# Two-layer network: gated long convolution, latent attention, expert-choice mixture-of-experts, final norm

A Trainium2 kernel in Tile, and a series of changes to it. Each change is traced through the code, then its result is given.

The kernel keeps the 512 x 1024 activations in `x_sb` and runs a gated long-convolution layer and a latent-attention layer, each followed by an expert-choice mixture of 16 experts, and then the final norm. In the attention loop, step i computes `scores(i)`, later steps transpose the probabilities with `probs_T`, and `values` finishes a head into `oT`, which `op1.part` multiplies by split output weights. A `Router` folds four chunks of 128 tokens into each expert's 64 largest probabilities inside the tile `cand`, and `moe` turns the 64th into a threshold. Large tiles share 17 slots of tag "S", quarter-size tiles share 13 of tag "t2", and matmul outputs share eight PSUM banks. Semaphores are generated from the tile accesses in code order, and a tile waits for a slot at its first write.

## The inputs

The reference program's inputs, by name, type and shape:

~~~text
x: float32 [1, 512, 1024]
c: float32 [1, 1024]
positions: int32 [1, 512]
ada_w: float32 [2, 1024, 6144]
ada_b: float32 [2, 6144]
norm_mix_g: float32 [2, 1024]
norm_ffn_g: float32 [2, 1024]
hy_w_in: float32 [1, 1024, 3072]
hy_b_in: float32 [1, 3072]
hy_conv_w: float32 [1, 3, 3072]
hy_conv_b: float32 [1, 3072]
hy_f_w1: float32 [1, 33, 64]
hy_f_b1: float32 [1, 64]
hy_f_w2: float32 [1, 64, 64]
hy_f_b2: float32 [1, 64]
hy_f_w3: float32 [1, 64, 2048]
hy_f_freq: float32 [1, 64]
hy_f_bias: float32 [1, 1, 1024]
hy_w_out: float32 [1, 1024, 1024]
hy_b_out: float32 [1, 1024]
mla_w_in: float32 [1, 1024, 448]
mla_q_norm_g: float32 [1, 256]
mla_w_qb: float32 [1, 256, 1536]
mla_kv_norm_g: float32 [1, 128]
mla_w_kvb: float32 [1, 128, 2048]
mla_w_out: float32 [1, 1024, 1024]
moe_w_router: float32 [2, 1024, 16]
moe_w_gate: float32 [2, 16, 1024, 1024]
moe_w_up: float32 [2, 16, 1024, 1024]
moe_w_down: float32 [2, 16, 1024, 1024]
final_norm_g: float32 [1024]
~~~

## The kernel

This version passes the check below. Parts that the changes do not touch are left out, as marked.

~~~python
import math
from contextlib import ExitStack
import concourse.bass as bass
import concourse.tile as tile
from concourse import mybir
from concourse.masks import make_identity
FT = mybir.dt.float32
FR = mybir.dt.float32r
BF16 = mybir.dt.bfloat16
I32 = mybir.dt.int32
U32 = mybir.dt.uint32
AF = mybir.ActivationFunctionType
OP = mybir.AluOpType
AX = mybir.AxisListType
P = 128
D = 1024
T = 512
NC = T // P
KD = D // P
HL = 512
EPS = 1e-6
NE = 16
CAP = 64
FF = 1024
HEADS = 8
SM_SCALE = 1.0 / math.sqrt(192.0)
TWO_PI = 2.0 * math.pi
MAGIC = 12582912.0
PI_A = 6.28125
PI_B = TWO_PI - PI_A
def build(tc, ins, out, dbg=None):
    nc = tc.nc
    ctx = ExitStack()
    with ctx:
        _build(ctx, tc, nc, ins, out, dbg)
def _build(ctx, tc, nc, I, out, dbg):
    V, S, G, TE = nc.vector, nc.scalar, nc.gpsimd, nc.tensor
    per = ctx.enter_context(tc.tile_pool(name="per", bufs=1))
    big = ctx.enter_context(tc.tile_pool(name="big", bufs=17))
    med = ctx.enter_context(tc.tile_pool(name="med", bufs=4))
    t2p = ctx.enter_context(tc.tile_pool(name="t2p", bufs=13))
    sm = ctx.enter_context(tc.tile_pool(name="sm", bufs=1))
    psp = ctx.enter_context(tc.tile_pool(name="psp", bufs=8, space=bass.MemoryType.PSUM))
    def slot(shape, name, dt=FT):
        return big.tile(shape, dt, name=name, tag="S")
    def t2(name, shape=None, dt=FT):
        return t2p.tile(shape or [P, HL], dt, name=name, tag="t2")
    def t4(shape, name):
        return med.tile(shape, FT, name=name, tag="t4")
    def bank(name="bk"):
        return psp.tile([P, HL], FT, name=name, tag="bk")
    def tap(name, ap):
        if dbg and name in dbg:
            nc.sync.dma_start(dbg[name], ap)
    def dram(name):
        return I[name]
    TT = V.tensor_tensor
    load = nc.sync.dma_start
    def split(hi, lo, src):
        S.copy(hi, src)
        TT(lo, src, hi.bitcast(FT), op=OP.subtract)
    def mm3(ps, terms):
        n = len(terms)
        for i, (ah, al, bh, bl) in enumerate(terms):
            TE.matmul(ps, ah, bh, start=(i == 0), stop=False)
            TE.matmul(ps, ah, bl, start=False, stop=False)
            TE.matmul(ps, al, bh, start=False, stop=(i == n - 1))
    def dview(name):
        return dram(name)[0].rearrange("(p o) -> p o", o=1)
    zf = t2("zf")
    load(zf[0:33, :], dram("k_zf"))
    wf = sm.tile([64, 3, 64], FT, name="wf")
    load(wf[0:33, 0, :], dram("hy_f_w1")[0])
    fb = sm.tile([P, 3], FT, name="fb")
# ... lines 75 to 94 left out
    def ada_load(l, g, k):
        w_v = dram("ada_w")[l].rearrange("(k p) n -> p k n", p=P)
        w = slot([P, 2048], "ada_w")
        load(w, w_v[:, k, g * 2048:(g + 1) * 2048])
        ada_q.append((l, g, k, w))
    dl = slot([P, D], "dl")
    load(dl, dram("k_delta").rearrange("(o n) -> o n", o=1).to_broadcast([P, D]))
    tq = sm.tile([P, 4], FT, name="tq")
    load(tq, dram("k_tq"))
    ada_load(0, 0, 0)
    fbias = per.tile([P, D], FT, name="fbias", tag="gbc")
    load(fbias[0:1], dram("hy_f_bias")[0])
    x_sb = per.tile([P, NC, D], FT, name="x_sb")
# ... lines 108 to 111 left out
    pos_i = sm.tile([4, P], I32, name="pos_i")
# ... lines 113 to 122 left out
    wrs = per.tile([P, 2, KD, NE], FT, name="wrs")
    ivf = sm.tile([P, 32], FT, name="ivf")
    Cm, Sm, IC, IS = (dft[:, i] for i in range(4))
    def late_loads():
        load(dft[:, 2:4], dram("k_dft")[2:4].rearrange("s r q m -> q s r m"))
        for l in range(2):
            load(wrs[:, l], dram("moe_w_router")[l].rearrange("(k p) e -> p k e", p=P))
        load(ivf, dram("k_invf").rearrange("(o n) -> o n", o=1).to_broadcast([P, 32]))
    ident = per.tile([P, P], FT, name="ident")
    make_identity(nc, ident)
    half = per.tile([P, NC], FT, name="half")
    V.memset(half, -0.5)
    iota1 = per.tile([P, CAP], FT, name="iota1")
    G.iota(iota1, pattern=[[1, CAP]], base=1, channel_multiplier=0, allow_small_or_imprecise_dtypes=True)
    ones = per.tile([P, P], FT, name="ones")
    V.memset(ones, 1.0)
    ones_b = per.tile([P, P], BF16, name="ones_b")
    V.memset(ones_b, 1.0)
    tri0 = t2("tri0", [P, P])
    G.iota(tri0, pattern=[[1, P]], base=0, channel_multiplier=-1, allow_small_or_imprecise_dtypes=True)
    tri_b = per.tile([P, P], BF16, name="tri_b")
    V.tensor_scalar(tri_b, tri0, 0.0, None, op0=OP.is_ge)
    sel16 = per.tile([P, NE], FT, name="sel16")
    V.tensor_copy(sel16, ident[:, 0:NE])
    for j in range(1, 4):
        V.tensor_add(sel16, sel16, ident[:, 32 * j:32 * j + NE])
    cols1 = per.tile([P, 120], FT, name="cols1")
    cols2 = per.tile([P, 43], FT, name="cols2")
    ab = per.tile([P, 96], FT, name="ab")
    pos_c = per.tile([P, NC], FT, name="pos_c")
    b_in = cols1[:, 0:24]
# ... lines 154 to 157 left out
    gq = cols2[:, 40:42]
    gkv = cols2[:, 42:43]
    csr = per.tile([P, KD, 32], FT, name="csr")
    mods = {}
    def ada_step():
        l, g, k, w = ada_q.pop(0)
        if k == 0:
            ada_acc[l, g] = bank("ada")
        acc = ada_acc[l, g]
        for j in range(4):
            TE.matmul(acc[32 * j:32 * j + 32, :], csr[:, k, :], w[:, j * HL:(j + 1) * HL],
                      start=(k == 0), stop=(k == KD - 1))
        if k == KD - 1:
            row = t2("adarow")
            S.copy(row, acc)
            return lambda: ada_cols(l, g, row)
        return None
    def ada_cols(l, g, row):
        pt = bank("adat")
        for i in range(4):
            TE.transpose(pt[:, i * P:(i + 1) * P], row[:, i * P:(i + 1) * P], ident)
        col = per.tile([P, 4, 4], FT, name=f"mod{l}{g}")
        o = l * 48 + g * 16
        V.tensor_add(col, pt.rearrange("p (i j x) -> p j i x", i=4, x=32)[:, :, :, 0],
                     ab[:, o:o + 16].rearrange("p (j i) -> p j i", i=4))
        mods[l, g] = col.rearrange("p j i -> p (j i)")
    def bcast_cols(col8):
        dst = per.tile([P, D], FT, name="gbc", tag="gbc")
        for h in range(2):
            pb = bank("bc")
            for i in range(4):
                k = h * 4 + i
                dg = sm.tile([P, P], FT, name="dgp", tag="dgp", bufs=2)
                V.tensor_scalar(dg, ident, col8[:, k:k + 1], None, op0=OP.mult)
                TE.matmul(pb[:, i * P:(i + 1) * P], ones, dg, start=True, stop=True)
            S.copy(dst[:, h * HL:(h + 1) * HL], pb)
        return dst
    def scale_cols(col8, g, name):
        a = per.tile([P, KD], FT, name=name)
        V.scalar_tensor_tensor(a, col8, 1.0, g, op0=OP.add, op1=OP.mult)
        return a
    def rstd_of(src, n, width, name, late=False):
        ss = sm.tile([P, n], FT, name=name + "_ss")
        for c in range(n):
            scr = t2("scr").bitcast(BF16)
            S.activation(scr[:, 0:width], src(c), AF.Square, accum_out=ss[:, c:c + 1])
        def fin():
            r = sm.tile([P, n], FT, name=name + "_r")
            V.tensor_scalar(r, ss, 1.0 / width, EPS, op0=OP.mult, op1=OP.add)
            G.tensor_tensor(r, r, half[:, 0:n], op=OP.pow)
            return r
        return fin if late else fin()
    def diags(r, n):
        dg = t2("dg", [P, 4, P])
        for c in range(n):
            V.tensor_scalar(dg[:, c, :], ident, r[:, c:c + 1], None, op0=OP.mult)
        return dg
    def normed(r):
        xh = [slot([P, 2, D], "xh") for _ in range(2)]
        for c in range(NC):
            S.activation(xh[c // 2][:, c % 2, :], x_sb[:, c, :], AF.Copy, scale=r[:, c:c + 1])
        return xh
    def normed_T(xh):
        xT = [slot([P, 4, T], "xhT") for _ in range(2)]
        for k in range(KD):
            pt = bank("hmt")
            for c in range(NC):
                TE.transpose(pt[:, c * P:(c + 1) * P], xh[c // 2][:, c % 2, k * P:(k + 1) * P], ident)
            (V.tensor_copy if k % 2 else S.copy)(xT[k // 4][:, k % 4, :], pt)
        return xT
# ... lines 228 to 253 left out
    def f_layer(lhsT, rhs, i, n, dst):
        pb = bank("f")
        TE.matmul(pb[0:n, :], lhsT, rhs, start=True, stop=True)
        ang = t2("fang")
        V.tensor_scalar(ang[0:n], pb[0:n, :], fb[0:n, i:i + 1], fb[0:n, 2:3], op0=OP.add, op1=OP.mult)
        red = t2("fred")
        reduce_angle(red[0:n], ang[0:n], 0.0)
        S.activation(dst[0:n], red[0:n], AF.Sin)
    region = ExitStack()
    ET = mybir.EngineType
# ... lines 264 to 282 left out
    def decay(r):
        decs[r] = t4([P, D], "dec")
        S.activation(decs[r], dl, AF.Exp, scale=tq[:, r:r + 1])
# ... lines 286 to 318 left out
    w1b = per.tile([P, 24], FT, name="w1b")
    edge = per.tile([P, 24, 2], FT, name="edge")
# ... lines 321 to 326 left out
    NQ = 4
    QW = D // NQ
# ... lines 329 to 341 left out
    Ks = []
    def filter_chunk(ch, late=False):
        h, o = divmod(ch * P, HL)
        sl = slice(o, o + P)
# ... lines 346 to 369 left out
    PRE = 4
    win_v = dram("hy_w_in")[0].rearrange("(k p) n -> p k n", p=P)
    todo = [(0, g, k) for k in range(KD) for g in (1, 2)] + [(1, 0, k) for k in range(KD)]
    def ada_more(n):
        for _ in range(n):
            if todo:
                ada_load(*todo.pop(0))
    def fill(n):
        for _ in range(n):
            if fins:
                fins.pop(0)()
            if ada_q:
                f = ada_step()
                if f:
                    fins.append(f)
    raws = {}
    order = [(2, 0), (1, 0), (0, 0), (2, 1), (1, 1), (0, 1), (2, 2), (1, 2), (2, 3), (1, 3), (0, 2), (0, 3)]
    def fetch_raw(n):
        while len(raws) < min(n, len(order)):
            o, q = order[len(raws)]
            w = slot([P, KD, QW], "win")
            load(w, win_v[:, :, o * D + q * QW:o * D + (q + 1) * QW])
            raws[o, q] = w
    def split_unit(o, q, i):
        ws = slot([P, 2, KD, P], "wsp", FR)
        src = raws[o, q][:, :, i * P:(i + 1) * P]
        S.copy(ws[:, 0], src)
        G.tensor_tensor(ws[:, 1], src, ws[:, 0].bitcast(FT), op=OP.subtract)
        return ws
    def conv_chunk(ws, cc, dst):
        pb = bank("u")
        mm3(pb, [(ws[:, 0, k], ws[:, 1, k], *hm(k)) for k in range(KD)])
        S.activation(dst, pb, AF.Identity, bias=w1b[:, cc:cc + 1], scale=cw[1][:, cc:cc + 1])
        V.scalar_tensor_tensor(dst[:, 1:T], pb[:, 0:T - 1], cw[0][:, cc:cc + 1], dst[:, 1:T], op0=OP.mult, op1=OP.add)
        V.scalar_tensor_tensor(dst[:, 0:T - 1], pb[:, 1:T], cw[2][:, cc:cc + 1], dst[:, 0:T - 1], op0=OP.mult, op1=OP.add)
        V.tensor_add(dst[:, 0:T:T - 1], dst[:, 0:T:T - 1], edge[:, cc, :])
    def z_T(z):
        pz = bank("pz")
        zv = z.rearrange("p (q r) -> p r q", r=4)
        for r in range(4):
            TE.transpose(pz[:, r * P:(r + 1) * P], zv[:, r, :], ident)
        zt = t2("zt", [P, 4, P])
        S.copy(zt.rearrange("p r n -> p (r n)"), pz)
        return zt
    def z_dft(ch, zt):
# ... lines 415 to 422 left out
        K = Ks[ch // 2][:, ch % 2]
# ... lines 424 to 443 left out
    def inverse(ch, Gz, x0):
        if ch % 2 == 0:
            yTs.append(slot([P, 2, 2, T], "yT", FR))
        py = bank("py")
        for r in range(4):
            for g, M in ((0, IC), (1, IS)):
                TE.matmul(py[:, r * P:(r + 1) * P], Gz[:, r, g], M[:, r, :], start=(g == 0), stop=(g == 1))
        xv = x0.rearrange("p (q r) -> p r q", r=4)
        TT(xv, py.rearrange("p (r q) -> p r q", r=4), xv, op=OP.mult)
        split(yTs[ch // 2][:, ch % 2, 0], yTs[ch // 2][:, ch % 2, 1], x0)
    def add_gated(c, h, pb, g1bc):
        sl = slice(h * HL, (h + 1) * HL)
        tm = t2("tm")
        V.tensor_mul(tm, pb, g1bc[:, sl])
        V.tensor_add(x_sb[:, c, sl], x_sb[:, c, sl], tm)
    class OutProj:
        def __init__(self, w_dram, lhs, lo_eng):
            self.w_v = w_dram.rearrange("(k p) n -> p k n", p=P)
            self.raw, self.ws, self.lhs, self.lo = [], [], lhs, lo_eng
            self.pb = {}
        def fetch(self):
            a = len(self.raw)
            w = slot([P, 2, D], "wo")
            load(w, self.w_v[:, 2 * a:2 * a + 2, :])
            self.raw.append(w)
        def split(self):
            w = self.raw[len(self.ws)]
            h, lo = slot([P, 2, D], "woh", FR), slot([P, 2, D], "wol", FR)
            for i in range(2):
                S.copy(h[:, i], w[:, i])
                (TT if i else self.lo)(lo[:, i], w[:, i], h[:, i].bitcast(FT), op=OP.subtract)
            self.ws.append((h, lo))
        def part(self, c, h, a):
            if (c, h) not in self.pb:
                self.pb[c, h] = bank("po")
            pb = self.pb[c, h]
            wh, wl = self.ws[a]
            cs_, hs_ = slice(c * P, (c + 1) * P), slice(h * HL, (h + 1) * HL)
            for i in range(2):
                k = 2 * a + i
                ah, al = (t[:, cs_] for t in self.lhs(k))
                TE.matmul(pb, ah, wh[:, i, hs_], start=(k == 0), stop=False)
                TE.matmul(pb, ah, wl[:, i, hs_], start=False, stop=False)
                TE.matmul(pb, al, wh[:, i, hs_], start=False, stop=(k == KD - 1))
    CH = [(c, h) for c in range(NC) for h in range(2)]
    class WeightStream:
        def __init__(self, l):
            self.items = [(l, n, e, a) for e in range(NE) for n in ("moe_w_gate", "moe_w_up", "moe_w_down") for a in range(4)]
            self.tiles = []
        def fetch(self, n):
            while len(self.tiles) < min(n, len(self.items)):
                l, name, e, a = self.items[len(self.tiles)]
                src = dram(name)[l, e].rearrange("(k p) n -> p k n", p=P)
                if (e, name) == (NE - 1, "moe_w_down"):
                    w = slot([P, 4, HL], "w")
                    k0 = 4 * (a % 2)
                    load(w, src[:, k0:k0 + 4, (a // 2) * HL:(a // 2 + 1) * HL])
                else:
                    w = slot([P, 2, FF], "w")
                    load(w, src[:, 2 * a:2 * a + 2, :])
                self.tiles.append(w)
        def get(self, e, m):
            self.fetch((e * 3 + m + 1) * 4)
            ts = self.tiles[(e * 3 + m) * 4:(e * 3 + m) * 4 + 4]
            if (e, m) == (NE - 1, 2):
                return lambda k, h: ts[2 * h + k // 4][:, k % 4, :]
            return lambda k, h: ts[k // 2][:, k % 2, h * HL:(h + 1) * HL]
    def moe_prep(l, A2, B2):
        wra = t2("wra", [P, KD, 32])
        V.memset(wra, 0.0)
        TT(wra[:, :, 0:NE], wrs[:, l], A2[:, :, None].to_broadcast([P, KD, NE]), op=OP.mult)
        B2r = t4([P, KD, P], "B2r")
        V.tensor_copy(B2r, B2[:, :, None].to_broadcast([P, KD, P]))
        pbz = bank("rb")
        for k in range(KD):
            TE.matmul(pbz[:, 0:NE], B2r[:, k, :], wrs[:, l, k, :], start=(k == 0), stop=(k == KD - 1))
        rb = sm.tile([P, NE], FT, name="rbias")
        V.tensor_copy(rb, pbz[:, 0:NE])
        return wra, rb
    class Router:
        def __init__(self, l, A2, B2):
            self.l, self.A2, self.B2 = l, A2, B2
            self.wra, self.rb = moe_prep(l, A2, B2)
            self.ss = sm.tile([P, NC, 2], FT, name="xss")
            self.r = sm.tile([P, NC], FT, name="xn_r")
            self.lg = sm.tile([P, NC, NE], FT, name="lgt")
            self.cand, self.sorts = None, []
        def half(self, c, h):
            scr = t2("scr").bitcast(BF16)
            S.activation(scr[:, 0:HL], x_sb[:, c, h * HL:(h + 1) * HL], AF.Square, scale=1.0 / 32.0,
                         accum_out=self.ss[:, c, h:h + 1])
        def chunk(self, c):
            ss, r, lg = self.ss, self.r[:, c:c + 1], self.lg[:, c, :]
            if self.cand is None:
                self.cand = t2("cand")
                self.top = self.cand[0:NE, HL - CAP:HL]
            xT = t4([P, KD, P], "x1T")
            for kh in range(2):
                pt = bank("x1t")
                for i in range(4):
                    k = kh * 4 + i
                    TE.transpose(pt[:, i * P:(i + 1) * P], x_sb[:, c, k * P:(k + 1) * P], ident)
                (V.tensor_copy if kh else S.copy)(xT[:, 4 * kh:4 * kh + 4, :], pt.rearrange("p (i q) -> p i q", i=4))
            V.scalar_tensor_tensor(r, ss[:, c, 0:1], EPS, ss[:, c, 1:2], op0=OP.add, op1=OP.add)
            G.tensor_tensor(r, r, half[:, 0:1], op=OP.pow)
            pl = bank("lg")
            for rr in range(2):
                for j in range(4):
                    TE.matmul(pl[32 * j:32 * j + 32, 0:P], self.wra[:, rr * 4 + j, :], xT[:, rr * 4 + j, :],
                              start=(rr == 0), stop=(rr == 1))
            part = t2("lpart", [P, P])
            V.tensor_copy(part, pl[:, 0:P])
            TE.matmul(pl[:, P:P + NE], part, sel16, start=True, stop=True)
            V.scalar_tensor_tensor(lg, pl[:, P:P + NE], r, self.rb, op0=OP.mult, op1=OP.add)
            mx = sm.tile([P, 3], FT, name="lmx", tag="lmx", bufs=2)
            V.tensor_reduce(out=mx[:, 0:1], in_=lg, op=OP.max, axis=AX.X)
            V.tensor_scalar(mx[:, 0:1], mx[:, 0:1], -1.0, None, op0=OP.mult)
            S.activation(lg, lg, AF.Exp, bias=mx[:, 0:1], accum_out=mx[:, 1:2])
            V.reciprocal(mx[:, 2:3], mx[:, 1:2])
            V.tensor_scalar(lg, lg, mx[:, 2:3], None, op0=OP.mult)
            TE.transpose(pl[0:NE, 2 * P:3 * P], lg, ident)
            o = (0, P, 2 * P + CAP, 0)[c]
            n = CAP if c else 0
            cand = self.cand[0:NE, o:o + n + P]
            V.tensor_copy(cand[:, n:], pl[0:NE, 2 * P:3 * P])
            o = (P, 2 * P + CAP, 0, HL - CAP)[c]
            self.sorts.append((self.cand[0:NE, o:o + CAP], cand))
        def sort(self):
            dst, cand = self.sorts.pop(0)
            for i in range(0, CAP, 8):
                V.max(out=dst[:, i:i + 8], in_=cand)
                if i + 8 < CAP:
                    V.match_replace(out=cand, in_to_replace=dst[:, i:i + 8], in_values=cand, imm_value=-1.0)
    def moe(rt, g2, ws, early, on_half, on_chunk):
        A2, B2, r, lg = rt.A2, rt.B2, rt.r, rt.lg
        pf = bank("pf")
        TE.transpose(pf[:, HL - NE:HL], rt.top[:, CAP - 1:CAP].to_broadcast([NE, P]), ident[0:NE, 0:NE])
        thr = pf[:, None, HL - NE:HL].to_broadcast([P, NC, NE])
        m2 = sm.tile([P, 2, NC, NE], BF16, name="m2")
        TT(m2[:, 0], lg, thr, op=OP.is_gt)
        TT(m2[:, 1], lg, thr, op=OP.is_equal)
        pv = pf[:, 0:2 * NC * NE].rearrange("p (s c e) -> p s c e", s=2, c=NC)
        TE.matmul(pv, tri_b, m2, start=True, stop=False)
        for c in range(1, NC):
            TE.matmul(pv[:, :, c:], ones_b, m2[:, :, 0:NC - c], start=False, stop=False)
        for c in range(NC):
            TE.matmul(pv[:, 1], ones_b, m2[:, 0, c:c + 1].to_broadcast([P, NC, NE]), start=False, stop=(c == NC - 1))
        sv2 = sm.tile([P, 2, NC, NE], FT, name="sv2")
        V.tensor_mul(sv2, pv, m2)
        sv = sv2[:, 0]
        V.tensor_add(sv, sv, sv2[:, 1])
        gb, acc = [], []
        xt = [x_sb[:, 2 * i:2 * i + 2] for i in range(2)]
        def hots(dst, pr, f):
            for e in range(2):
                for c in range(NC):
                    V.tensor_scalar(dst[:, c, e, :], iota1, sv[:, c, 2 * pr + e:2 * pr + e + 1], f(c, 2 * pr + e),
                                    op0=OP.is_equal, op1=OP.mult)
            return dst
        def gather_hots(pr):
            return hots(t2("ohT", [P, NC, 2, CAP]), pr, lambda c, e: r[:, c:c + 1])
        def gather(q, ohT):
            pg = bank("pg")
            for c in range(NC):
                for kh in range(2):
                    TE.matmul(pg[64 * kh:64 * kh + 64, :], ohT[:, c, q, :], x_sb[:, c, kh * HL:(kh + 1) * HL],
                              start=(c == 0), stop=(c == NC - 1))
            xg = t2("xg")
            S.copy(xg[:, 0:256], pg[:, 0:256])
            V.tensor_copy(xg[:, 256:512], pg[:, 256:512])
            pt = bank("pgt")
            for i in range(4):
                TE.transpose(pt[:, i * P:(i + 1) * P], xg[:, i * P:(i + 1) * P], ident)
            xs = t2("xs", [P, KD, CAP])
            for i in range(4):
                for kh in range(2):
                    k, o = 4 * kh + i, i * P + 64 * kh
                    if kh:
                        V.tensor_scalar(xs[:, k, :], pt[:, o:o + 64], A2[:, k:k + 1], B2[:, k:k + 1], op0=OP.mult, op1=OP.add)
                    else:
                        S.activation(xs[:, k, :], pt[:, o:o + 64], AF.Identity, bias=B2[:, k:k + 1], scale=A2[:, k:k + 1])
            return xs
        def scatter_hots(pr):
            og = t4([P, NC, 4, CAP], "og")
            last = pr + 1 == NE // 2
            hots(og[:, :, 0:4:2] if last else og[:, :, 0:2], pr, lambda c, e: lg[:, c, e:e + 1])
            if last:
                V.tensor_copy(og[:, :, 1:4:2], og[:, :, 0:4:2])
            else:
                V.tensor_copy(og[:, :, 2], og[:, :, 0])
            starts = (0, 2) if last else (0, 1)
            oh = []
            for o0 in starts:
                po = bank("oh")
                for c in range(NC):
                    TE.transpose(po[:, c * P:(c + 1) * P], og[:, c, o0:o0 + 2].rearrange("p e s -> p (e s)"), ident)
                o = t2("oh")
                S.copy(o, po)
                oh.append(o)
            return oh
        def gate_up(e, xs):
            acts = []
            for m in range(2):
                wt = ws.get(e, m)
                pb = bank("gu")
                for k in range(KD):
                    for f in range(2):
                        TE.matmul(pb[64 * f:64 * f + 64, :], xs[:, k, :],
                                  wt(k, f), start=(k == 0), stop=(k == KD - 1))
                acts.append(pb)
            sg = t2("sg")
            S.activation(sg, acts[0], AF.Silu)
            V.tensor_mul(sg, acts[1], sg)
            return sg
        def hid_T(sg):
            ph = bank("ph")
            for i in range(4):
                TE.transpose(ph[:, i * P:(i + 1) * P], sg[:, i * P:(i + 1) * P], ident)
            hT = t2("hT", [P, 4, 2, CAP])
            S.copy(hT.rearrange("p i f c -> p (i f c)"), ph)
            return hT
        def down(e, q, hT, pye):
            wd = ws.get(e, 2)
            alone = e >= NE - 2
            kd = [(k, dh) for k in range(KD) for dh in range(2)]
            if alone:
                kd.sort(key=lambda t: (t[1], t[0]) if e == NE - 1 else (t[0] // 2, t[1], t[0]))
            for k, dh in kd:
                f, i = divmod(k, 4)
                po = 64 * (k % 2 if alone else q ^ dh)
                TE.matmul(pye[dh][po:po + 64, :], hT[:, i, f, :], wd(k, dh),
                          start=(k < 1 + alone), stop=(k > KD - 2 - alone))
# ... lines 676 to 685 left out
            def scaled(dh):
                yes[dh] = t2("ye")
                V.tensor_mul(yes[dh], pye[dh], gb[0][:, dh * HL:(dh + 1) * HL])
# ... lines 689 to 702 left out
        for pr in range(NE // 2):
# ... lines 704 to 725 left out
            ss = sm.tile([P, NC, 2], FT, name="xs2", tag="xs2", bufs=2)
            def lastc(c, dh):
                scr = t2("scr").bitcast(BF16)
                S.activation(scr[:, 0:HL], x_sb[:, c, dh * HL:(dh + 1) * HL], AF.Square, scale=1.0 / 32.0,
                             accum_out=ss[:, c, dh:dh + 1])
                if not dh:
                    on_half(c)
                else:
                    r = sm.tile([P, 1], FT, name="xr", tag="xr", bufs=4)
                    V.scalar_tensor_tensor(r, ss[:, c, 0:1], EPS, ss[:, c, 1:2], op0=OP.add, op1=OP.add)
                    G.tensor_tensor(r, r, half[:, 0:1], op=OP.pow)
                    on_chunk(c, r)
# ... lines 738 to 761 left out
    def do_T(ch):
        zts[ch] = z_T(cvs.pop(ch))
    def do_dft(ch):
        Gzs[ch] = z_dft(ch, zts.pop(ch))
    def do_inv(ch):
        inverse(ch, Gzs.pop(ch), x0s.pop(ch))
# ... lines 768 to 770 left out
    for u, (o, q, i) in enumerate(units):
        if u + 1 < len(units):
            fetch_raw(raw_pos[units[u + 1][0:2]] + 2)
            if u + 1 == len(wss):
                wss.append(split_unit(*units[u + 1]))
        ws = wss[u]
        ch = 2 * q + i
        dst = t2("cv" if o == 2 else "cx")
        conv_chunk(ws, o * KD + ch, dst)
        if o == 2:
            cvs[ch] = dst
        elif o == 1:
            V.tensor_mul(cvs[ch], cvs[ch], dst)
            tasks += [(u + 1, do_T, ch), (u + 2, do_dft, ch), (max(u + 5, x_done[q, i] + 1), do_inv, ch)]
        else:
            x0s[ch] = dst
        for t in sorted([t for t in tasks if t[0] <= u], key=lambda t: t[0]):
            t[1](t[2])
            tasks.remove(t)
        if u > 0:
            ada_more(1 if u < 22 else 9)
        if u > 1:
            fill(1)
        if u in (20, 23):
            op0.fetch()
        if u == 22:
            op0.split()
    op0.split()
    op0.fetch()
    op0.fetch()
    for c, h in CH[:2]:
        op0.part(c, h, 0)
    while ada_q or fins:
        fill(1)
    stream0 = WeightStream(0)
    g1bc = bcast_cols(mods[0, 1][:, 0:8])
    bo = t4([P, D], "bo")
    load(bo, dram("hy_b_out").to_broadcast([P, D]))
    A2 = scale_cols(mods[0, 2][:, 0:8], gffn[0], "A2")
    B2 = mods[0, 1][:, 8:16]
    for c, h in CH[2:4]:
        op0.part(c, h, 0)
    tasks.sort(key=lambda t: t[0])
    for _, f, ch in tasks[:-1]:
        f(ch)
    op0.split()
    for c, h in CH[:4]:
        op0.part(c, h, 1)
    tasks[-1][1](tasks[-1][2])
    op0.split()
    V.tensor_mul(bo, bo, g1bc)
    for c in range(NC):
        V.tensor_add(x_sb[:, c, :], x_sb[:, c, :], bo)
    rt = Router(0, A2, B2)
    for c, h in CH[:4]:
        op0.part(c, h, 2)
    for c, h in CH:
        for a in range(3 if (c, h) in CH[:4] else 0, 4):
            op0.part(c, h, a)
            if c > 1 and (h, a) == (0, 0):
                rt.chunk(c - 1)
                rt.sort()
        add_gated(c, h, op0.pb[c, h], g1bc)
        rt.half(c, h)
        if (c, h) == (1, 0):
            rt.chunk(0)
        if c == 1 and h:
            stream0.fetch(12)
    rt.chunk(NC - 1)
    for _ in range(2):
        rt.sort()
    tap("x1", x_sb)
    m10 = mods[1, 0]
    A1b = scale_cols(m10[:, 8:16], gmix[1], "A1b")
    win_s, wqs, xhs = [], [], []
    rots = []
    todo += [(1, g, k) for g in (1, 2) for k in range(KD)]
    def mla_early():
        stream0.fetch(16 * 12)
        raw = []
        for a in range(2):
            w = slot([P, 4, 448], "mwin")
            load(w, dram("mla_w_in")[0].rearrange("(k p) n -> p k n", p=P)[:, 4 * a:4 * a + 4, :])
            raw.append(w)
        ang = t2("ang", [P, NC, 32])
        for c in range(NC):
# ... lines 857 to 865 left out
    def mla_half(c):
        if c < NC - 1:
            return
        for a in range(2):
            w, h, lo = raws[a], slot([P, 4, 448], "mwh", FR), slot([P, 4, 448], "mwl", FR)
            for i in range(0, 4, 2):
                S.copy(h[:, i:i + 2], w[:, i:i + 2])
                (TT if i else G.tensor_tensor)(lo[:, i:i + 2], w[:, i:i + 2], h[:, i:i + 2].bitcast(FT), op=OP.subtract)
            win_s.append((h, lo))
    def mla_chunk(c, r):
        if c % 2 == 0:
            xhs.append(slot([P, 2, D], "xh"))
        xh = xhs[-1][:, c % 2, :]
        S.activation(xh[:, 0:HL], x_sb[:, c, 0:HL], AF.Copy, scale=r)
        V.tensor_scalar(xh[:, HL:], x_sb[:, c, HL:], r, None, op0=OP.mult)
    moe(rt, mods[0, 2][:, 8:16], stream0, mla_early, mla_half, mla_chunk)
    tap("x2", x_sb)
    sn, co = rots
# ... lines 884 to 886 left out
    for a in range(2):
        w = slot([P, 1536], "mwq")
        load(w, dram("mla_w_qb")[0][a * P:(a + 1) * P, :])
        wqs.append(w)
    xT = [slot([P, 4, T], "xhT") for _ in range(2)]
    for c in range(NC):
        for kh in range(2):
            pt = bank("hmt")
            for i in range(4):
                k = 4 * kh + i
                TE.transpose(pt[:, i * P:(i + 1) * P], xhs[c // 2][:, c % 2, k * P:(k + 1) * P], ident)
            (V.tensor_copy if kh else S.copy)(xT[kh][:, :, c * P:(c + 1) * P], pt.rearrange("p (i q) -> p i q", i=4))
    fill(2)
    hm = modulated(xT, A1b, m10[:, 0:8])
    fill(1)
    a_sb = slot([P, NC, 448], "a_sb")
    lat = slot([P, 3, T], "lat")
    lt = slot([P, 2, NC, P], "lt", FR)
    qps = [slot([P, 4, T], "qps", FR) for _ in range(2)]
    wv_v = wkv.rearrange("p (h s x) -> p h s x", h=8, s=2)[:, :, 1, :]
    kr = t2("kr", [P, NC, 2, 2, 32])
    qds, dgs = {}, {}
    def rope(dst, src, n, c):
        cb_ = co[:, c, None, None, :].to_broadcast([P, n, 2, 32])
        sb_ = sn[:, c, None, None, :].to_broadcast([P, n, 2, 32])
        tc_, ts_ = t2("rc", [P, HL // 64, 2, 32]), t2("rs", [P, HL // 64, 2, 32])
        TT(tc_[:, 0:n], src, cb_, op=OP.mult)
        TT(ts_[:, 0:n], src, sb_, op=OP.mult)
        TT(dst[:, :, 0], tc_[:, 0:n, 0], ts_[:, 0:n, 1], op=OP.subtract)
        TT(dst[:, :, 1], tc_[:, 0:n, 1], ts_[:, 0:n, 0], op=OP.add)
    def a_chunk(c):
        pb = bank("a")
        mm3(pb[:, 0:448], [(*(t[:, c * P:(c + 1) * P] for t in hm(k)), *(t[:, k % 4, :] for t in win_s[k // 4])) for k in range(KD)])
        S.copy(a_sb[:, c, :], pb[:, 0:448])
        st = sm.tile([P, 2], FT, name="lst", tag="lst", bufs=2)
        scr = t2("scr").bitcast(BF16)
        S.activation(scr[:, 0:256], a_sb[:, c, 0:256], AF.Square, scale=1.0 / 16.0, accum_out=st[:, 0:1])
        S.activation(scr[:, 0:128], a_sb[:, c, 256:384], AF.Square, scale=1.0 / 16.0, accum_out=st[:, 1:2])
        V.tensor_scalar(st[:, 0:1], st[:, 0:1], EPS, None, op0=OP.add)
        V.tensor_scalar(st[:, 1:2], st[:, 1:2], 2.0, EPS, op0=OP.mult, op1=OP.add)
        G.tensor_tensor(st, st, half[:, 0:2], op=OP.pow)
        dg = t2("dg", [P, 2, P])
        for i in range(2):
            V.tensor_scalar(dg[:, i, :], ident, st[:, i:i + 1], None, op0=OP.mult)
        dgs[c] = dg
        ckv = a_sb[:, c, 256:384]
        S.activation(lt[:, 0, c], ckv, AF.Copy, scale=st[:, 1:2])
        V.scalar_tensor_tensor(lt[:, 1, c], ckv, st[:, 1:2], lt[:, 0, c].bitcast(FT), op0=OP.mult, op1=OP.subtract)
        rope(kr[:, c, 0:1], a_sb[:, c, 384:448].rearrange("p (n s f) -> p n s f", n=1, s=2), 1, c)
        V.tensor_copy(kr[:, c, 1], kr[:, c, 0])
    def lat_chunk(c):
        pt = bank("lat")
        for i in range(3):
            TE.matmul(pt[:, i * P:(i + 1) * P], a_sb[:, c, i * P:(i + 1) * P], dgs[c][:, i // 2, :], start=True, stop=True)
        for i in range(3):
            V.tensor_scalar(lat[:, i, c * P:(c + 1) * P], pt[:, i * P:(i + 1) * P], (gq[:, 0:1], gq[:, 1:2], gkv)[i], None, op0=OP.mult)
    def qpe_chunk(c):
        pb = bank("qpe")
        for k in range(2):
            pe_v = wqs[k].rearrange("p (h x) -> p h x", x=192)[:, :, 128:192]
            TE.matmul(pb.rearrange("p (h x) -> p h x", x=64), lat[:, k, c * P:(c + 1) * P], pe_v, start=(k == 0), stop=(k == 1))
        qr = t2("qr", [P, 8, 2, 32])
        rope(qr, pb.rearrange("p (n s f) -> p n s f", s=2, f=32), 8, c)
        qd = t4([P, 8, 2, 64], "qd")
        S.copy(qd, qr.rearrange("p n s f -> p n (s f)")[:, :, None, :].to_broadcast([P, 8, 2, 64]))
        qds[c] = qd
    def qpe_T(c):
        for g in range(2):
            pt = bank("qpt")
            for i in range(4):
                TE.transpose(pt[:, i * P:(i + 1) * P], qds[c][:, 4 * g + i].rearrange("p a f -> p (a f)"), ident)
            dst = qps[g][:, :, c * P:(c + 1) * P]
            pv = pt.rearrange("p (i q) -> p i q", i=4)
            S.copy(dst, pv)
            TT(dst[64:128], pv[64:128], dst[64:128].bitcast(FT), op=OP.subtract)
    a_chunk(0)
    ada_more(2)
    fill(1)
    a_chunk(1)
    junk = sm.tile([P, 1], FT, name="junk")
    S.activation(junk, half[:, 0:1], AF.Exp)
    lat_chunk(0)
    a_chunk(2)
    lat_chunk(1)
    a_chunk(3)
    lat_chunk(2)
    qpe_chunk(0)
    qpe_chunk(1)
    lat_chunk(3)
    fill(1)
    qpe_chunk(2)
    fill(1)
    qpe_chunk(3)
    def head_qk(hd):
        res = []
        pb = bank("qn")
        for k in range(2):
            TE.matmul(pb, wqs[k][:, hd * 192:hd * 192 + 128], lat[:, k, :], start=(k == 0), stop=(k == 1))
        res.append(pb)
        pb = bank("kn")
        TE.matmul(pb, wkv[:, hd * 256:hd * 256 + 128], lat[:, 2, :], start=True, stop=True)
        res.append(pb)
        out_ = []
        for pb in res:
            h, lo = t2("qkh", None, FR), t2("qkl", None, FR)
            split(h, lo, pb)
            out_ += [h, lo]
        return out_
# ... lines 995 to 998 left out
    for c in range(NC):
        TE.transpose(pk[:, c * P:(c + 1) * P], kr[:, c].rearrange("p n s f -> p (n s f)"), ident)
    kph, kpl = t2("kph", None, FR), t2("kpl", None, FR)
    split(kph, kpl, pk)
    qpe_T(2)
    qpe_T(3)
    fill(1)
    oT = []
    op1 = OutProj(dram("mla_w_out")[0], lambda k: (oT[k // 2][:, k % 2, 0], oT[k // 2][:, k % 2, 1]), G.tensor_tensor)
    stream1 = WeightStream(1)
    pTs = {}
    LOOK = 2
    def scores(i):
        hd, qc = divmod(i, NC)
        qs = slice(qc * P, (qc + 1) * P)
        qh, ql, kh, kl = hqk[hd]
        pb = bank("s")
        qp = qps[hd // 4][:, hd % 4, qs]
        TE.matmul(pb, qh[:, qs], kh, start=True, stop=False)
        TE.matmul(pb, qh[:, qs], kl, start=False, stop=False)
        TE.matmul(pb, ql[:, qs], kh, start=False, stop=False)
        TE.matmul(pb, qp, kph, start=False, stop=False)
        TE.matmul(pb, qp, kpl, start=False, stop=True)
        st = sm.tile([P, 3], FT, name="st", bufs=4)
        V.tensor_reduce(out=st[:, 0:1], in_=pb, op=OP.max, axis=AX.X)
        V.tensor_scalar(st[:, 0:1], st[:, 0:1], -SM_SCALE, None, op0=OP.mult)
        pe = t2("pe")
        S.activation(pe, pb, AF.Exp, scale=SM_SCALE, bias=st[:, 0:1], accum_out=st[:, 1:2])
        V.reciprocal(st[:, 2:3], st[:, 1:2])
        V.tensor_scalar(pe, pe, st[:, 2:3], None, op0=OP.mult)
        return pe
    def probs_T(i, pe):
        hd, qc = divmod(i, NC)
        if qc == 0:
            pTs[hd] = [slot([P, NC, T], "pT", FR) for _ in range(2)]
        pt = bank("pt")
        for kc in range(NC):
            TE.transpose(pt[:, kc * P:(kc + 1) * P], pe[:, kc * P:(kc + 1) * P], ident)
        split(*(t[:, :, qc * P:(qc + 1) * P] for t in pTs[hd]), pt.rearrange("p (i q) -> p i q", i=4))
    def values(hd):
        pl = bank("ol")
        ph, pw = pTs[hd]
        mm3(pl, [(lt[:, 0, kc], lt[:, 1, kc], ph[:, kc], pw[:, kc]) for kc in range(NC)])
        ol = t4([P, HL], "ol")
        S.activation(ol, pl, AF.Copy, scale=gkv)
        po = bank("o")
        TE.matmul(po, wv_v[:, hd], ol, start=True, stop=True)
        if hd % 2 == 0:
            oT.append(slot([P, 2, 2, T], "oT", FR))
        split(oT[-1][:, hd % 2, 0], oT[-1][:, hd % 2, 1], po)
    pes = {}
    n = HEADS * NC
    for i in range(n + LOOK + 1):
        if i < n:
            if i % NC == 2 and i // NC + 1 < HEADS:
                hqk[i // NC + 1] = head_qk(i // NC + 1)
            ada_more(1)
            fill(1)
            pes[i] = scores(i)
        if i in (18, 27, 29):
            op1.fetch()
        if i in (19, 28, 30):
            op1.split()
        if i == 22:
            m11, m12 = mods[1, 1], mods[1, 2]
            A2b = scale_cols(m12[:, 0:8], gffn[1], "A2b")
            B2b = m11[:, 8:16]
            g1bc = bcast_cols(m11[:, 0:8])
            rt = Router(1, A2b, B2b)
        if i >= n:
            op1.part(*CH[i - n], 0)
        j = i - LOOK - 1
        if j >= 0 and j % NC == NC - 1:
            if j == n - 1:
                for c, h in CH[LOOK + 1:4]:
                    op1.part(c, h, 0)
                for c, h in CH[:4]:
                    op1.part(c, h, 1)
            values(j // NC)
        j += 1
        if 0 <= j < n:
            probs_T(j, pes.pop(j))
    op1.fetch()
    op1.split()
    for c, h in CH[:4]:
        op1.part(c, h, 2)
    for c, h in CH:
        for a in range(3 if (c, h) in CH[:4] else 0, 4):
            op1.part(c, h, a)
            if c > 1 and (h, a) == (0, 0):
                rt.chunk(c - 1)
                rt.sort()
        add_gated(c, h, op1.pb[c, h], g1bc)
        rt.half(c, h)
        if (c, h) == (1, 0):
            rt.chunk(0)
        if c == 1 and h:
            stream1.fetch(12)
    rt.chunk(NC - 1)
    for _ in range(2):
        rt.sort()
    tap("x3", x_sb)
    fgs = []
    o_v = out[0].rearrange("(c p) d -> p c d", p=P)
    def out_early():
        fg = t4([P, D], "fg")
        load(fg[0:1], dram("final_norm_g").rearrange("(o n) -> o n", o=1))
        for h in range(2):
            sl = slice(h * HL, (h + 1) * HL)
            pb = bank("fg")
            TE.matmul(pb, ones[0:1, :], fg[0:1, sl], start=True, stop=True)
            S.copy(fg[:, sl], pb)
        fgs.append(fg)
    def out_half(c):
        if c < 2:
            G.tensor_tensor(x_sb[:, c, 0:HL], x_sb[:, c, 0:HL], fgs[0][:, 0:HL], op=OP.mult)
    def out_chunk(c, r):
        for h in range(2):
            sl = slice(h * HL, (h + 1) * HL)
            if h == 0 and c < 2:
                S.activation(x_sb[:, c, sl], x_sb[:, c, sl], AF.Copy, scale=r)
            else:
                V.scalar_tensor_tensor(x_sb[:, c, sl], x_sb[:, c, sl], r, fgs[0][:, sl], op0=OP.mult, op1=OP.mult)
            load(o_v[:, c, sl], x_sb[:, c, sl])
    moe(rt, m12[:, 8:16], stream1, out_early, out_half, out_chunk)
def shape_constants():
    import numpy as np
    f32 = np.float32
    L = T
# ... lines 1128 to 1147 left out
_INS = ['x', 'c', 'positions', 'ada_w', 'ada_b', 'norm_mix_g', 'norm_ffn_g', 'hy_w_in', 'hy_b_in', 'hy_conv_w',
# ... lines 1149 to 1151 left out
def kernel(**inputs):
    import numpy as np
    import concourse.bacc as bacc
    from concourse.bass_utils import run_bass_kernel_spmd
    nc = bacc.Bacc("TRN2", target_bir_lowering=False, num_devices=1)
    arrays, handles = {}, {}
    data = {name: np.ascontiguousarray(inputs[name]) for name in _INS}
    data.update(shape_constants())
    for name, a in data.items():
        arrays[f"in_{name}"] = a
        handles[name] = nc.dram_tensor(f"in_{name}", a.shape, mybir.dt.from_np(a.dtype), kind="ExternalInput").ap()
    o = nc.dram_tensor("out_0", (1, T, D), FT, kind="ExternalOutput").ap()
# ... lines 1164 to 1168 left out
~~~

## The check

Each version is built for the chip and then run in the instruction-level simulator with its race detector on. The run must end, and the outputs must be finite and agree with the reference within bounds. A version can fail by a data race (a PSUM bank conflict among them), a semaphore race, a deadlock, NaN or inf, wrong values, a read of memory that it has not written, or a refusal by the build. The simulator fills memory that was never written with NaN and refuses most reads of bytes that still belong to an earlier tile. Tile gives a tile its slot at its first write; tiles of one tag take their slots in the order in which the code first writes them, while other ready work may be reordered; a deadlock over slots is found when the kernel is built.

## Change 1, to the kernel above

~~~diff
--- before.py
+++ after.py
@@ -1039,7 +1039,7 @@
         pl = bank("ol")
         ph, pw = pTs[hd]
         mm3(pl, [(lt[:, 0, kc], lt[:, 1, kc], ph[:, kc], pw[:, kc]) for kc in range(NC)])
-        ol = t4([P, HL], "ol")
+        ol = t2("ol")
         S.activation(ol, pl, AF.Copy, scale=gkv)
         po = bank("o")
         TE.matmul(po, wv_v[:, hd], ol, start=True, stop=True)
@@ -1067,7 +1067,10 @@
             rt = Router(1, A2b, B2b)
         if i >= n:
             op1.part(*CH[i - n], 0)
-        j = i - LOOK - 1
+        j = i - LOOK
+        if 0 <= j < n:
+            probs_T(j, pes.pop(j))
+        j -= 1
         if j >= 0 and j % NC == NC - 1:
             if j == n - 1:
                 for c, h in CH[LOOK + 1:4]:
@@ -1075,9 +1078,6 @@
                 for c, h in CH[:4]:
                     op1.part(c, h, 1)
             values(j // NC)
-        j += 1
-        if 0 <= j < n:
-            probs_T(j, pes.pop(j))
     op1.fetch()
     op1.split()
     for c, h in CH[:4]:
~~~

The change moves `ol` from the `t4` tiles to the `t2` tiles and calls `probs_T` before `values` in each iteration. Two things are to be checked: whether the 17 slots of tag "S" can hold two heads' `pTs` at once beside the other live tiles, and whether the 13 slots of tag "t2" can hold `ol` beside `hqk`, `kph`, `kpl`, `wra` and the pending `pes`.

At i = 30 tag "S" holds `lt`, `qps[1]`, `wkv` (granting it a slot), three `oT` tiles and three `woh`/`wol` pairs, twelve in all. The pairs of heads 6 and 7 bring it to 16 of 17, and the third `wo` tile needs the seventeenth only until `op1.split` has read it, so the overlap fits.

At i = 22, `head_qk(6)` has written four "t2" tiles, and `scores(23)` still needs the four of `hqk[5]`. `kph` and `kpl` make ten, and `Router(1, A2b, B2b)` writes `wra`. `probs_T(20)` frees one `pe`, leaving those of steps 21 and 22. That is 8 + 2 + 1 + 2 = 13. `values(4)` now needs a fourteenth for `ol`.

`TE.matmul(po, wv_v[:, hd], ol, start=True, stop=True)` is the first write of `bank("o")` and needs `ol`. The readers that would free a slot are `scores(23)` and later scores, `probs_T(21)` and `probs_T(22)`, and `rt.chunk` for `wra`. All of them write banks that come after that one in tag "bk", whose first writes keep code order. `ol` waits for them, and they wait for `ol`: deadlock.

Verdict: it deadlocks.

Result: the version deadlocked.

~~~text
DeadlockException: Deadlock detected!
Tile dgp_7347 (needed by I-7348, InstTensorScalarPtr from kernel.py::191) is waiting for a slot of tag 'dgp' (without tag= or offset=, a tile's tag is its name) of pool 'sm' (bufs=2); all of that tag's slots are held by dgp_7341, dgp_7344.
Tile ol_6378 (needed by I-6379, InstActivation from kernel.py::1043) is waiting for a slot of tag 't2' of pool 't2p' (bufs=13); all of that tag's slots are held by kph_5582, kpl_5583, pe_6269, pe_6302, qkh_6163, qkh_6167, qkh_6285, qkh_6289, qkl_6164, qkl_6168, qkl_6286, qkl_6290, wra_6337.
If the tiles on a line above must be live at the same time, raise bufs= for their tag or give some of them another tag.
  line 1164, in kernel: with tile.TileContext(nc) as tc:
~~~

## Change 2, to the kernel above

~~~diff
--- before.py
+++ after.py
@@ -1007,7 +1007,7 @@
     op1 = OutProj(dram("mla_w_out")[0], lambda k: (oT[k // 2][:, k % 2, 0], oT[k // 2][:, k % 2, 1]), G.tensor_tensor)
     stream1 = WeightStream(1)
     pTs = {}
-    LOOK = 2
+    LOOK = 3
     def scores(i):
         hd, qc = divmod(i, NC)
         qs = slice(qc * P, (qc + 1) * P)
~~~

The change raises `LOOK` from 2 to 3, so `scores` runs one more step ahead of `probs_T` and `values`. Two things are to be checked: whether the 13 slots of tag "t2" can hold the additional `pe` beside `hqk`, `kph`, `kpl` and `wra`, and whether `op1.part` still runs part 0 exactly once, before part 1, for each entry of `CH[:4]`.

At i = 22 `hqk[5]` and `hqk[6]` hold eight "t2" slots, `kph` and `kpl` two, and the `pe` tiles of steps 19 to 21 three: 13. The `pe` of step 22 waits for `probs_T(19)`, whose transposes write a bank and need no "t2" slot. `wra` then waits for `scores(23)`, whose matmuls are the last readers of `hqk[5]` and free four. At i = 26 `hqk[6]`, `kph`, `kpl`, `wra` and three `pe` tiles make ten, so three tiles of `hqk[7]` fit. The fourth waits for `probs_T(23)`, and the next `pe` waits for the matmuls of `scores(27)`, which finish with `hqk[6]`. Each release needs only a bank, so no circle forms.

The loop now ends at i = 35. `op1.part(*CH[i - n], 0)` runs at i = 32 to 35, for `CH[0]` to `CH[3]`. At i = 35, j is 31, `CH[LOOK + 1:4]` is `CH[4:4]`, which is empty, and part 1 follows for `CH[:4]`. Part 0 therefore runs once per entry, and always first.

Verdict: it passes the check.

Result: the version passed the check.

## Change 3, to the kernel above

~~~diff
--- before.py
+++ after.py
@@ -901,7 +901,7 @@
     fill(1)
     a_sb = slot([P, NC, 448], "a_sb")
     lat = slot([P, 3, T], "lat")
-    lt = slot([P, 2, NC, P], "lt", FR)
+    vt = [slot([P, 2, D], "vt") for _ in range(2)]
     qps = [slot([P, 4, T], "qps", FR) for _ in range(2)]
     wv_v = wkv.rearrange("p (h s x) -> p h s x", h=8, s=2)[:, :, 1, :]
     kr = t2("kr", [P, NC, 2, 2, 32])
@@ -929,9 +929,6 @@
         for i in range(2):
             V.tensor_scalar(dg[:, i, :], ident, st[:, i:i + 1], None, op0=OP.mult)
         dgs[c] = dg
-        ckv = a_sb[:, c, 256:384]
-        S.activation(lt[:, 0, c], ckv, AF.Copy, scale=st[:, 1:2])
-        V.scalar_tensor_tensor(lt[:, 1, c], ckv, st[:, 1:2], lt[:, 0, c].bitcast(FT), op0=OP.mult, op1=OP.subtract)
         rope(kr[:, c, 0:1], a_sb[:, c, 384:448].rearrange("p (n s f) -> p n s f", n=1, s=2), 1, c)
         V.tensor_copy(kr[:, c, 1], kr[:, c, 0])
     def lat_chunk(c):
@@ -940,6 +937,11 @@
             TE.matmul(pt[:, i * P:(i + 1) * P], a_sb[:, c, i * P:(i + 1) * P], dgs[c][:, i // 2, :], start=True, stop=True)
         for i in range(3):
             V.tensor_scalar(lat[:, i, c * P:(c + 1) * P], pt[:, i * P:(i + 1) * P], (gq[:, 0:1], gq[:, 1:2], gkv)[i], None, op0=OP.mult)
+    def v_chunk(c):
+        for h in range(2):
+            pb = bank("v")
+            TE.matmul(pb.rearrange("p (h x) -> p h x", x=P), lat[:, 2, c * P:(c + 1) * P], wv_v[:, 4 * h:4 * h + 4, :], start=True, stop=True)
+            S.copy(vt[c // 2][:, c % 2, h * HL:(h + 1) * HL], pb)
     def qpe_chunk(c):
         pb = bank("qpe")
         for k in range(2):
@@ -968,13 +970,17 @@
     lat_chunk(0)
     a_chunk(2)
     lat_chunk(1)
+    v_chunk(0)
     a_chunk(3)
     lat_chunk(2)
     qpe_chunk(0)
+    v_chunk(1)
     qpe_chunk(1)
     lat_chunk(3)
     fill(1)
+    v_chunk(2)
     qpe_chunk(2)
+    v_chunk(3)
     fill(1)
     qpe_chunk(3)
     def head_qk(hd):
@@ -1030,23 +1036,19 @@
     def probs_T(i, pe):
         hd, qc = divmod(i, NC)
         if qc == 0:
-            pTs[hd] = [slot([P, NC, T], "pT", FR) for _ in range(2)]
+            pTs[hd] = slot([P, NC, T], "pT")
         pt = bank("pt")
         for kc in range(NC):
             TE.transpose(pt[:, kc * P:(kc + 1) * P], pe[:, kc * P:(kc + 1) * P], ident)
-        split(*(t[:, :, qc * P:(qc + 1) * P] for t in pTs[hd]), pt.rearrange("p (i q) -> p i q", i=4))
+        V.tensor_copy(pTs[hd][:, :, qc * P:(qc + 1) * P], pt.rearrange("p (i q) -> p i q", i=4))
     def values(hd):
-        pl = bank("ol")
-        ph, pw = pTs[hd]
-        mm3(pl, [(lt[:, 0, kc], lt[:, 1, kc], ph[:, kc], pw[:, kc]) for kc in range(NC)])
-        ol = t4([P, HL], "ol")
-        S.activation(ol, pl, AF.Copy, scale=gkv)
         po = bank("o")
-        TE.matmul(po, wv_v[:, hd], ol, start=True, stop=True)
+        for kc in range(NC):
+            TE.matmul(po, vt[kc // 2][:, kc % 2, hd * P:(hd + 1) * P], pTs[hd][:, kc, :], start=(kc == 0), stop=(kc == NC - 1))
         if hd % 2 == 0:
             oT.append(slot([P, 2, 2, T], "oT", FR))
         split(oT[-1][:, hd % 2, 0], oT[-1][:, hd % 2, 1], po)
-    pes = {}
+    pes, ols = {}, []
     n = HEADS * NC
     for i in range(n + LOOK + 1):
         if i < n:
@@ -1067,7 +1069,10 @@
             rt = Router(1, A2b, B2b)
         if i >= n:
             op1.part(*CH[i - n], 0)
-        j = i - LOOK - 1
+        j = i - LOOK
+        if 0 <= j < n:
+            probs_T(j, pes.pop(j))
+        j -= 1
         if j >= 0 and j % NC == NC - 1:
             if j == n - 1:
                 for c, h in CH[LOOK + 1:4]:
@@ -1075,9 +1080,6 @@
                 for c, h in CH[:4]:
                     op1.part(c, h, 1)
             values(j // NC)
-        j += 1
-        if 0 <= j < n:
-            probs_T(j, pes.pop(j))
     op1.fetch()
     op1.split()
     for c, h in CH[:4]:
~~~

The change computes every head's values ahead of the attention loop into `vt`, replaces the split `pTs` pair with one fp32 tile, drops `lt`, and calls `probs_T` before `values`. Two things are to be checked: whether each `v_chunk` reads `lat` columns already written and lays heads out in `vt` as `values` reads them, and whether the 17 slots of tag "S" cover all tiles live together.

`v_chunk(c)` reads `lat[:, 2, c * P:(c + 1) * P]`, and `lat_chunk(c)` stands above each call: 1 above `v_chunk(0)`, 2 above `v_chunk(1)`, 3 above `v_chunk(2)` and `v_chunk(3)`. Half h multiplies heads 4h to 4h+3, 128 columns each, into columns 512h onward. Head hd therefore starts at 128 · hd, where `values` reads `hd * P:(hd + 1) * P`. The gain `gkv` is already in `lat`, so dropping the scale on `ol` loses nothing.

`vt[0]` is first written while `a_chunk(3)` is still ahead. `win_s` holds four slots, `wqs` two, `a_sb` and `lat` one each. Granting four to the halves behind `hm`, one to `wkv` and both loads of `ada_more(2)` gives 15, and `vt[0]` is the sixteenth. `vt[1]` and `qps` come after `a_chunk(3)` has released `hm` and `win_s`. At i = 30 `vt` holds two, `qps[1]` one, `oT` three, `woh`/`wol` six, and heads 6 and 7 one each: 14 of 17. `lat`, `wqs` and `wkv` ended with `head_qk(7)` at i = 26.

Verdict: it passes the check.

Result: the version passed the check.

## Change 4, on top of change 3

~~~diff
--- before.py
+++ after.py
@@ -136,12 +136,9 @@
     G.iota(iota1, pattern=[[1, CAP]], base=1, channel_multiplier=0, allow_small_or_imprecise_dtypes=True)
     ones = per.tile([P, P], FT, name="ones")
     V.memset(ones, 1.0)
-    ones_b = per.tile([P, P], BF16, name="ones_b")
-    V.memset(ones_b, 1.0)
-    tri0 = t2("tri0", [P, P])
-    G.iota(tri0, pattern=[[1, P]], base=0, channel_multiplier=-1, allow_small_or_imprecise_dtypes=True)
-    tri_b = per.tile([P, P], BF16, name="tri_b")
-    V.tensor_scalar(tri_b, tri0, 0.0, None, op0=OP.is_ge)
+    tri = per.tile([P, P], FT, name="tri")
+    G.iota(tri, pattern=[[1, P]], base=0, channel_multiplier=-1, allow_small_or_imprecise_dtypes=True)
+    V.tensor_scalar(tri, tri, 0.0, None, op0=OP.is_ge)
     sel16 = per.tile([P, NE], FT, name="sel16")
     V.tensor_copy(sel16, ident[:, 0:NE])
     for j in range(1, 4):
@@ -562,12 +559,12 @@
             V.reciprocal(mx[:, 2:3], mx[:, 1:2])
             V.tensor_scalar(lg, lg, mx[:, 2:3], None, op0=OP.mult)
             TE.transpose(pl[0:NE, 2 * P:3 * P], lg, ident)
-            o = (0, P, 2 * P + CAP, 0)[c]
-            n = CAP if c else 0
+            o, n = ((0, 0), (0, P), (2 * P, CAP), (0, CAP))[c]
             cand = self.cand[0:NE, o:o + n + P]
             V.tensor_copy(cand[:, n:], pl[0:NE, 2 * P:3 * P])
-            o = (P, 2 * P + CAP, 0, HL - CAP)[c]
-            self.sorts.append((self.cand[0:NE, o:o + CAP], cand))
+            if c:
+                dst = self.top if c == NC - 1 else self.cand[0:NE, 2 * P - o:2 * P - o + CAP]
+                self.sorts.append((dst, cand))
         def sort(self):
             dst, cand = self.sorts.pop(0)
             for i in range(0, CAP, 8):
@@ -579,19 +576,18 @@
         pf = bank("pf")
         TE.transpose(pf[:, HL - NE:HL], rt.top[:, CAP - 1:CAP].to_broadcast([NE, P]), ident[0:NE, 0:NE])
         thr = pf[:, None, HL - NE:HL].to_broadcast([P, NC, NE])
-        m2 = sm.tile([P, 2, NC, NE], BF16, name="m2")
+        m2 = sm.tile([P, 2, NC, NE], FT, name="m2")
         TT(m2[:, 0], lg, thr, op=OP.is_gt)
         TT(m2[:, 1], lg, thr, op=OP.is_equal)
         pv = pf[:, 0:2 * NC * NE].rearrange("p (s c e) -> p s c e", s=2, c=NC)
-        TE.matmul(pv, tri_b, m2, start=True, stop=False)
+        TE.matmul(pv, tri, m2, start=True, stop=False)
         for c in range(1, NC):
-            TE.matmul(pv[:, :, c:], ones_b, m2[:, :, 0:NC - c], start=False, stop=False)
+            TE.matmul(pv[:, :, c:], ones, m2[:, :, 0:NC - c], start=False, stop=False)
         for c in range(NC):
-            TE.matmul(pv[:, 1], ones_b, m2[:, 0, c:c + 1].to_broadcast([P, NC, NE]), start=False, stop=(c == NC - 1))
-        sv2 = sm.tile([P, 2, NC, NE], FT, name="sv2")
-        V.tensor_mul(sv2, pv, m2)
-        sv = sv2[:, 0]
-        V.tensor_add(sv, sv, sv2[:, 1])
+            TE.matmul(pv[:, 1], ones, m2[:, 0, c:c + 1].to_broadcast([P, NC, NE]), start=False, stop=(c == NC - 1))
+        V.tensor_mul(m2, pv, m2)
+        sv = sm.tile([P, NC, NE], FT, name="sv")
+        V.tensor_add(sv, m2[:, 0], m2[:, 1])
         gb, acc = [], []
         xt = [x_sb[:, 2 * i:2 * i + 2] for i in range(2)]
         def hots(dst, pr, f):
@@ -829,7 +825,8 @@
             op0.part(c, h, a)
             if c > 1 and (h, a) == (0, 0):
                 rt.chunk(c - 1)
-                rt.sort()
+                if c == NC - 1:
+                    rt.sort()
         add_gated(c, h, op0.pb[c, h], g1bc)
         rt.half(c, h)
         if (c, h) == (1, 0):
@@ -1048,7 +1045,7 @@
         if hd % 2 == 0:
             oT.append(slot([P, 2, 2, T], "oT", FR))
         split(oT[-1][:, hd % 2, 0], oT[-1][:, hd % 2, 1], po)
-    pes, ols = {}, []
+    pes = {}
     n = HEADS * NC
     for i in range(n + LOOK + 1):
         if i < n:
@@ -1089,7 +1086,8 @@
             op1.part(c, h, a)
             if c > 1 and (h, a) == (0, 0):
                 rt.chunk(c - 1)
-                rt.sort()
+                if c == NC - 1:
+                    rt.sort()
         add_gated(c, h, op1.pb[c, h], g1bc)
         rt.half(c, h)
         if (c, h) == (1, 0):
@@ -1097,7 +1095,7 @@
         if c == 1 and h:
             stream1.fetch(12)
     rt.chunk(NC - 1)
-    for _ in range(2):
+    while rt.sorts:
         rt.sort()
     tap("x3", x_sb)
     fgs = []
~~~

The change builds the routing counts from fp32 `tri`, `ones` and `m2` instead of bf16 tiles, and cuts the router's sorts from four to three with a new layout of `cand`. Two things are to be checked: whether each write into `cand` by `chunk` or `sort` spares candidates that a pending sort still needs, and whether the `rt.sort` calls empty `rt.sorts` before `moe` reads `rt.top`.

`chunk(0)` fills columns 0–127 of `cand` and `chunk(1)` fills 128–255; the first entry reads 0–255 and writes 256–319. `chunk(2)` fills 320–447; the second entry reads 256–447 and writes 0–63. `chunk(3)` fills 64–191; the third reads 0–191 and writes `self.top`, 448–511. `chunk(2)` runs before the first sort but touches neither its source nor its destination. `chunk(3)` and the second sort do write inside 0–255. Under `if c == NC - 1:` the first sort stands after `rt.chunk(2)` and before `rt.chunk(NC - 1)`, so those columns are spent by then. The fill of -1.0 lies below every softmax probability, so each fold keeps true candidates.

`if c:` appends three entries per router. One is popped inside each loop. `for _ in range(2):` pops the other two for the first router, and `while rt.sorts:` does so for the second. The third pop writes `rt.top` before `moe` transposes its column `CAP - 1`. The counts are sums of at most 512 ones, exact in fp32, so the ranks in `sv` hold.

Verdict: it passes the check.

Result: the version passed the check.

## Change 5, on top of change 4

~~~diff
--- before.py
+++ after.py
@@ -588,6 +588,12 @@
         V.tensor_mul(m2, pv, m2)
         sv = sm.tile([P, NC, NE], FT, name="sv")
         V.tensor_add(sv, m2[:, 0], m2[:, 1])
+        wu = t2("warm")
+        G.tensor_copy(wu[0:NE, 0:8], rt.top[:, 8:8 + 8])
+        G.memset(wu, 0.0)
+        pw = bank("warm")
+        for _ in range(14):
+            TE.matmul(pw[:, 0:256], ident, wu[:, 0:256], start=True, stop=True)
         gb, acc = [], []
         xt = [x_sb[:, 2 * i:2 * i + 2] for i in range(2)]
         def hots(dst, pr, f):
@@ -834,7 +840,7 @@
         if c == 1 and h:
             stream0.fetch(12)
     rt.chunk(NC - 1)
-    for _ in range(2):
+    while rt.sorts:
         rt.sort()
     tap("x1", x_sb)
     m10 = mods[1, 0]
@@ -1086,8 +1092,6 @@
             op1.part(c, h, a)
             if c > 1 and (h, a) == (0, 0):
                 rt.chunk(c - 1)
-                if c == NC - 1:
-                    rt.sort()
         add_gated(c, h, op1.pb[c, h], g1bc)
         rt.half(c, h)
         if (c, h) == (1, 0):
~~~

The change adds fourteen warm-up matmuls on a zeroed `wu` in `moe`, drains the first router's sorts with a `while` loop, and removes the second router's sort from the `op1` loop. Two things are to be checked: whether `wu` and `pw` get and release their slots without blocking later tiles, and whether `rt.chunk(NC - 1)` leaves intact all `cand` values that the second router's pending sorts read.

`wu` is first written by `G.tensor_copy(wu[0:NE, 0:8], rt.top[:, 8:8 + 8])` and then by the memset. Its only readers are the fourteen matmuls, which use `ident` besides, and nothing reads `pw`. Earlier "t2" tiles such as `scr`, `tm` and `part` have their last uses before `moe`. Neither new tile waits on later code, so both slots are granted and returned.

The first router still sorts at `if c == NC - 1:` and then drains two entries. In the `op1` loop no sort remains, so `rt.chunk(NC - 1)` runs with two entries pending. The first names columns 0–255: `chunk(0)` in 0–127 and `chunk(1)` in 128–255. For c = 3, `o, n` is (0, 64), so `V.tensor_copy(cand[:, n:], pl[0:NE, 2 * P:3 * P])` overwrites 64–191.

The `while` loop then sorts columns that no longer hold tokens 64–191. Those tokens enter no fold, so `rt.top[:, CAP - 1:CAP]` is not the 64th largest of 512. `m2` selects by that threshold, `sv` ranks wrongly, and layer 1's experts serve the wrong tokens.

Verdict: it gives wrong values.

Result: the version gave wrong values.

~~~text
output 0 (1, 512, 1024): relative error 1.329e-01 (under 2e-2 is asked for); farthest at (0, 439, 551): 6.635258674621582 for -16.329795837402344
~~~

## Change 6, on top of change 4

~~~diff
--- before.py
+++ after.py
@@ -588,6 +588,12 @@
         V.tensor_mul(m2, pv, m2)
         sv = sm.tile([P, NC, NE], FT, name="sv")
         V.tensor_add(sv, m2[:, 0], m2[:, 1])
+        wu = t2("warm")
+        G.tensor_copy(wu[0:NE, 0:8], rt.top[:, 8:8 + 8])
+        G.memset(wu, 0.0)
+        pw = bank("warm")
+        for _ in range(14):
+            TE.matmul(pw[:, 0:256], ident, wu[:, 0:256], start=True, stop=True)
         gb, acc = [], []
         xt = [x_sb[:, 2 * i:2 * i + 2] for i in range(2)]
         def hots(dst, pr, f):
@@ -825,8 +831,6 @@
             op0.part(c, h, a)
             if c > 1 and (h, a) == (0, 0):
                 rt.chunk(c - 1)
-                if c == NC - 1:
-                    rt.sort()
         add_gated(c, h, op0.pb[c, h], g1bc)
         rt.half(c, h)
         if (c, h) == (1, 0):
@@ -834,7 +838,7 @@
         if c == 1 and h:
             stream0.fetch(12)
     rt.chunk(NC - 1)
-    for _ in range(2):
+    while rt.sorts:
         rt.sort()
     tap("x1", x_sb)
     m10 = mods[1, 0]
~~~

The change adds fourteen warm-up matmuls on a zeroed `wu` in `moe`, and moves all of the first router's sorts to a `while` loop after its last `rt.chunk`. Two things are to be checked: whether the ranges of `cand` that pending entries of `rt.sorts` name still hold their candidates when sorted, and whether `wu` is fully written before the matmuls into `pw` read it.

In the first router `chunk(0)` puts tokens 0–127 in columns 0–127 of `cand`, and `chunk(1)` puts tokens 128–255 in 128–255. The first entry of `rt.sorts` names 0–255 as its source. With the sort gone from the `op0` loop, `rt.chunk(NC - 1)` runs while that entry is pending. For c = 3, `o, n` is (0, 64), so `V.tensor_copy(cand[:, n:], pl[0:NE, 2 * P:3 * P])` writes columns 64–191. Tokens 64–191 are overwritten by tokens 384–511 before anything has sorted them.

`while rt.sorts:` then folds 0–255, 256–447 and 0–191 in turn, and no fold sees the lost 128 tokens. `rt.top[:, CAP - 1:CAP]` is thus not the 64th largest of 512. `thr` comes from it, `m2` compares all tokens with it, and `sv` assigns wrong ranks.

`G.memset(wu, 0.0)` covers all 128 x 512 elements after the small copy, and the matmuls read columns 0–255, so `wu` is sound. The second router keeps its sort in the loop, but layer 0's wrong dispatch has already spoiled `x_sb`.

Verdict: it gives wrong values.

Result: the version gave wrong values.

~~~text
output 0 (1, 512, 1024): relative error 3.643e-01 (under 2e-2 is asked for); farthest at (0, 511, 396): 18.538267135620117 for -25.34170150756836
~~~
